# Rebalanced row-adder schedule and a reordered closing of the last tile's expert accumulation, with an early Sqrt on the scalar engine

A Trainium2 kernel in raw Bass, reviewed for correctness before it was run.

## The reference

~~~python
import math
import jax, jax.numpy as jnp
from jax import lax
import numpy as np
D_MODEL = 1024
BATCH = 1
SEQ = 512
DEPTH = 1
DEC_BATCH = 1
DEC_SEQ = 32
PAST_LEN = 512
CHUNK = 64
Q_BLOCK = 128
EPS = 1e-6
NEG = -1e30
H_A = 8
DK_A = 64
DV_A = 2 * DK_A
H_B = 8
DK_B = 64
DV_B = 64
N_BUCKETS = 32
MAX_DIST = 128
N_BRANCH = 2
N_KEYS = 128
N_EXPERTS = N_KEYS * N_KEYS
PEER_HEADS = 8
PEER_TOPK = 16
D_QUERY = 256
PEER_BLOCK = 256
QA_W = H_A * 2 * DK_A
KA_W = H_A * 2 * DK_A
VA_W = H_A * DV_A
QB_W = H_B * DK_B
KB_W = H_B * DK_B
VB_W = H_B * DV_B
F_W = H_B
G_W = N_BRANCH * D_MODEL
PROJ_WIDTH = QA_W + KA_W + VA_W + QB_W + KB_W + VB_W + F_W + G_W
kernel_name = "diff_fox_peer_streaming_encoder_step"
def _rmsnorm(x, g):
    xf = x.astype(jnp.float32)
    y = xf * lax.rsqrt(jnp.mean(xf * xf, axis=-1, keepdims=True) + EPS)
    return (y * g.astype(jnp.float32)).astype(x.dtype)
def _lambda_init(layer_idx):
    return 0.8 - 0.6 * math.exp(-0.3 * layer_idx)
def _t5_bucket(rel):
    half = N_BUCKETS // 2
    max_exact = half // 2
    ret = jnp.where(rel > 0, half, 0)
    n = jnp.abs(rel)
    nf = jnp.maximum(n, 1).astype(jnp.float32)
    large = max_exact + (jnp.log(nf / max_exact) / math.log(MAX_DIST / max_exact)
                         * (half - max_exact)).astype(jnp.int32)
    large = jnp.minimum(large, half - 1)
    return ret + jnp.where(n < max_exact, n, large)
def _blocks(a):
    b, t = a.shape[:2]
    return jnp.moveaxis(a.reshape((b, t // Q_BLOCK, Q_BLOCK) + a.shape[2:]), 1, 0)
def _unblocks(a):
    nb, b, qb = a.shape[:3]
    return jnp.moveaxis(a, 0, 1).reshape((b, nb * qb) + a.shape[3:])
def _diff_attn(q, k, v, qpos, kpos, rel_bias, lam):
    s = jnp.einsum("bqhmd,bkhmd->bhmqk", q, k).astype(jnp.float32) * (DK_A ** -0.5)
    bias = rel_bias.astype(jnp.float32)[_t5_bucket(kpos[None, :] - qpos[:, None])]
    bias = jnp.transpose(bias, (2, 0, 1))[None, :, None]
    mask = (kpos[None, :] // CHUNK) <= (qpos[:, None] // CHUNK)
    p = jax.nn.softmax(jnp.where(mask, s + bias, NEG), axis=-1)
    a = p[:, :, 0] - lam * p[:, :, 1]
    return jnp.einsum("bhqk,bkhd->bqhd", a.astype(v.dtype), v)
def _fox_attn(q, k, v, cq, ck, qpos, kpos):
    s = jnp.einsum("bqhd,bkhd->bhqk", q, k).astype(jnp.float32) * (DK_B ** -0.5)
    s = s + jnp.transpose(cq, (0, 2, 1))[..., :, None] - jnp.transpose(ck, (0, 2, 1))[..., None, :]
    mask = kpos[None, :] <= qpos[:, None]
    p = jax.nn.softmax(jnp.where(mask, s, NEG), axis=-1)
    return jnp.einsum("bhqk,bkhd->bqhd", p.astype(v.dtype), v)
def _peer(h, wq, subkeys, u, v):
    bsz, t, d = h.shape
    n = bsz * t
    pad = (-n) % PEER_BLOCK
    xt = jnp.pad(h.reshape(n, d), ((0, pad), (0, 0)))
    def block(xb):
        q = (xb @ wq).reshape(PEER_BLOCK, PEER_HEADS, 2, D_QUERY // 2)
        sc = jnp.einsum("nhpc,hpkc->nhpk", q, subkeys).astype(jnp.float32)
        s1, i1 = lax.top_k(sc[:, :, 0], PEER_TOPK)
        s2, i2 = lax.top_k(sc[:, :, 1], PEER_TOPK)
        cand = (s1[..., :, None] + s2[..., None, :]).reshape(PEER_BLOCK, PEER_HEADS, PEER_TOPK * PEER_TOPK)
        cidx = (i1[..., :, None] * N_KEYS + i2[..., None, :]).reshape(PEER_BLOCK, PEER_HEADS, PEER_TOPK * PEER_TOPK)
        top_s, pos = lax.top_k(cand, PEER_TOPK)
        eidx = jnp.take_along_axis(cidx, pos, axis=-1)
        g = jax.nn.softmax(top_s, axis=-1)
        ue = jnp.take(u, eidx, axis=0)
        act = jax.nn.gelu(jnp.einsum("nhkd,nd->nhk", ue, xb), approximate=False)
        ve = jnp.take(v, eidx, axis=0)
        return jnp.einsum("nhk,nhkd->nd", (g * act.astype(jnp.float32)).astype(ve.dtype), ve)
    out = lax.map(block, xt.reshape(-1, PEER_BLOCK, d))
    return out.reshape(-1, d)[:n].reshape(bsz, t, d)
def _layer(x, pos0, past, rel_bias, lambda_init, w_in, b_f, lam_q1, lam_k1, lam_q2, lam_k2,
           subln_g, w_pa, w_pb, w_o, norm1_g, norm2_g, peer_wq, peer_subkeys, peer_u, peer_v):
    bsz, t = x.shape[:2]
    h = _rmsnorm(x, norm1_g)
    z = jnp.einsum("btd,de->bte", h, w_in)
    widths = [QA_W, KA_W, VA_W, QB_W, KB_W, VB_W, F_W]
    cuts = []
    acc = 0
    for wdt in widths:
        acc += wdt
        cuts.append(acc)
    qa, ka, va, qb, kb, vb, fl, gl = jnp.split(z, cuts, axis=-1)
    qa = qa.reshape(bsz, t, H_A, 2, DK_A)
    ka = ka.reshape(bsz, t, H_A, 2, DK_A)
    va = va.reshape(bsz, t, H_A, DV_A)
    qb = qb.reshape(bsz, t, H_B, DK_B)
    kb = kb.reshape(bsz, t, H_B, DK_B)
    vb = vb.reshape(bsz, t, H_B, DV_B)
    logf = jax.nn.log_sigmoid((fl + b_f).astype(jnp.float32))
    gates = jax.nn.sigmoid(gl).reshape(bsz, t, N_BRANCH, D_MODEL)
    f32 = jnp.float32
    lam = (jnp.exp(jnp.sum(lam_q1.astype(f32) * lam_k1.astype(f32)))
           - jnp.exp(jnp.sum(lam_q2.astype(f32) * lam_k2.astype(f32))) + lambda_init)
    qpos = pos0 + jnp.arange(t, dtype=jnp.int32)
    if past is None:
        ka_all, va_all, kb_all, vb_all, logf_all = ka, va, kb, vb, logf
    else:
        pk_a, pv_a, pk_b, pv_b, plogf = past
        ka_all = jnp.concatenate([pk_a, ka], axis=1)
        va_all = jnp.concatenate([pv_a, va], axis=1)
        kb_all = jnp.concatenate([pk_b, kb], axis=1)
        vb_all = jnp.concatenate([pv_b, vb], axis=1)
        logf_all = jnp.concatenate([plogf.astype(f32), logf], axis=1)
    kpos = jnp.arange(ka_all.shape[1], dtype=jnp.int32)
    c_all = jnp.cumsum(logf_all, axis=1)
    cq = c_all[:, c_all.shape[1] - t:]
    def attend(qa_, qb_, cq_, qpos_):
        oa_ = _diff_attn(qa_, ka_all, va_all, qpos_, kpos, rel_bias, lam)
        ob_ = _fox_attn(qb_, kb_all, vb_all, cq_, c_all, qpos_, kpos)
        return oa_, ob_
    if past is None:
        oa, ob = lax.map(lambda a: attend(*a),
                         (_blocks(qa), _blocks(qb), _blocks(cq), qpos.reshape(-1, Q_BLOCK)))
        oa, ob = _unblocks(oa), _unblocks(ob)
    else:
        oa, ob = attend(qa, qb, cq, qpos)
    oa = _rmsnorm(oa, subln_g) * (1.0 - lambda_init)
    ya = jnp.einsum("bte,ed->btd", oa.reshape(bsz, t, VA_W), w_pa)
    yb = jnp.einsum("bte,ed->btd", ob.reshape(bsz, t, VB_W), w_pb)
    merged = gates[:, :, 0] * ya + gates[:, :, 1] * yb
    x = x + jnp.einsum("btd,de->bte", merged, w_o)
    x = x + _peer(_rmsnorm(x, norm2_g), peer_wq, peer_subkeys, peer_u, peer_v)
    return x, (ka, va, kb, vb, logf.astype(kb.dtype))
def setup_inputs(seed: int = 0) -> dict:
    key = jax.random.key(seed)
    ks = jax.random.split(key, 26)
    f32 = jnp.float32
    def nrm(k, shape, scale):
        return jax.random.normal(k, shape, f32) * scale
    return {
        "x_prompt": nrm(ks[0], (BATCH, SEQ, D_MODEL), 1.0),
        "x_sample": nrm(ks[1], (DEC_BATCH, DEC_SEQ, D_MODEL), 1.0),
        "cache_a_k": nrm(ks[2], (DEPTH, DEC_BATCH, PAST_LEN, H_A, 2, DK_A), 1.0),
        "cache_a_v": nrm(ks[3], (DEPTH, DEC_BATCH, PAST_LEN, H_A, DV_A), 1.0),
        "cache_b_k": nrm(ks[4], (DEPTH, DEC_BATCH, PAST_LEN, H_B, DK_B), 1.0),
        "cache_b_v": nrm(ks[5], (DEPTH, DEC_BATCH, PAST_LEN, H_B, DV_B), 1.0),
        "cache_b_logf": jax.nn.log_sigmoid(3.0 + nrm(ks[6], (DEPTH, DEC_BATCH, PAST_LEN, H_B), 0.5)),
        "rel_bias": nrm(ks[7], (N_BUCKETS, H_A), 0.5),
        "w_in": nrm(ks[8], (DEPTH, D_MODEL, PROJ_WIDTH), D_MODEL ** -0.5),
        "b_f": 3.0 + nrm(ks[9], (DEPTH, H_B), 0.5),
        "lam_q1": nrm(ks[10], (DEPTH, DK_A), 0.1),
        "lam_k1": nrm(ks[11], (DEPTH, DK_A), 0.1),
        "lam_q2": nrm(ks[12], (DEPTH, DK_A), 0.1),
        "lam_k2": nrm(ks[13], (DEPTH, DK_A), 0.1),
        "subln_g": 1.0 + nrm(ks[14], (DEPTH, DV_A), 0.05),
        "w_pa": nrm(ks[15], (DEPTH, VA_W, D_MODEL), VA_W ** -0.5),
        "w_pb": nrm(ks[16], (DEPTH, VB_W, D_MODEL), VB_W ** -0.5),
        "w_o": nrm(ks[17], (DEPTH, D_MODEL, D_MODEL), D_MODEL ** -0.5),
        "norm1_g": 1.0 + nrm(ks[18], (DEPTH, D_MODEL), 0.05),
        "norm2_g": 1.0 + nrm(ks[19], (DEPTH, D_MODEL), 0.05),
        "peer_wq": nrm(ks[20], (DEPTH, D_MODEL, PEER_HEADS * D_QUERY), D_MODEL ** -0.5),
        "peer_subkeys": nrm(ks[21], (DEPTH, PEER_HEADS, 2, N_KEYS, D_QUERY // 2), (D_QUERY // 2) ** -0.5),
        "peer_u": nrm(ks[22], (DEPTH, N_EXPERTS, D_MODEL), D_MODEL ** -0.5),
        "peer_v": nrm(ks[23], (DEPTH, N_EXPERTS, D_MODEL), PEER_HEADS ** -0.5),
        "final_g": 1.0 + nrm(ks[24], (D_MODEL,), 0.05),
    }
def reference(x_prompt, x_sample, cache_a_k, cache_a_v, cache_b_k, cache_b_v, cache_b_logf,
              rel_bias, w_in, b_f, lam_q1, lam_k1, lam_q2, lam_k2, subln_g, w_pa, w_pb, w_o,
              norm1_g, norm2_g, peer_wq, peer_subkeys, peer_u, peer_v, final_g):
    past_len = cache_a_k.shape[2]
    yp, ys = x_prompt, x_sample
    new_p, new_s = [], []
    for l in range(DEPTH):
        li = _lambda_init(l)
        lw = (w_in[l], b_f[l], lam_q1[l], lam_k1[l], lam_q2[l], lam_k2[l], subln_g[l], w_pa[l], w_pb[l],
              w_o[l], norm1_g[l], norm2_g[l], peer_wq[l], peer_subkeys[l], peer_u[l], peer_v[l])
        yp, ep = _layer(yp, 0, None, rel_bias, li, *lw)
        past = (cache_a_k[l], cache_a_v[l], cache_b_k[l], cache_b_v[l], cache_b_logf[l])
        ys, es = _layer(ys, past_len, past, rel_bias, li, *lw)
        new_p.append(ep)
        new_s.append(es)
    def stack(entries, i):
        return jnp.stack([e[i] for e in entries], axis=0)
    y_prompt = _rmsnorm(yp, final_g)
    y_sample = _rmsnorm(ys, final_g)
    return (y_prompt, y_sample,
            stack(new_p, 0), stack(new_p, 1), stack(new_p, 2), stack(new_p, 3), stack(new_p, 4),
            stack(new_s, 0), stack(new_s, 1), stack(new_s, 2), stack(new_s, 3), stack(new_s, 4))
_drawn_inputs = setup_inputs
def setup_inputs(seed=0):
    import zlib
    import numpy as np
    out = dict(_drawn_inputs(seed))
    spreads = {}
    factors = {'cache_b_logf': 4.621, 'lam_q1': 6.36}
    for name, (base, spread) in spreads.items():
        noise = np.random.default_rng([zlib.crc32(name.encode()), seed]).standard_normal(out[name].shape)
        drawn = base * np.exp(spread * noise) if base else spread * noise
        out[name] = __import__('jax').numpy.asarray(drawn.astype(out[name].dtype))
    for name, factor in factors.items():
        out[name] = (out[name] * factor).astype(out[name].dtype)
    return out
~~~

## The kernel before

This version passed the check below.

Parts that the change does not touch are left out, as marked.

~~~python
import math
from contextlib import ExitStack
import concourse.bass as bass
import numpy as np
from concourse import mybir
F32 = mybir.dt.float32
I32 = mybir.dt.int32
U32 = mybir.dt.uint32
ALU = mybir.AluOpType
ACT = mybir.ActivationFunctionType
AX = mybir.AxisListType
P = 128
D = 1024
KT = D // P
SEQ = 512
DEC = 32
PAST = 512
NTOK = SEQ + DEC
TILES = 5
HEADS = 8
DKA = 64
DVA = 128
DVB = 64
N_BUCKETS = 32
MAX_DIST = 128
CHUNK = 64
EPS = 1e-6
NEG = -1e30
LAMBDA_INIT = 0.8 - 0.6 * math.exp(-0.3 * 0)
TOPK = 16
WIDE_ROWS = 4
PAIRS = WIDE_ROWS * TOPK + (TOPK - WIDE_ROWS) * WIDE_ROWS
SLOTS = HEADS * TOPK
N_KEYS = 128
PC = 16
CW = 256
WBUFS = 3
RING = 8
BLOCK = 4
HALF = BLOCK // 2
DIAGS = 9
STAGES = 3
QK_SCALE = DKA ** -0.5
REL = 384
AREA = 5120
JOINT = 3
WIDE = P + DEC
SPLIT = (1,)
TOPS = [(t, half) for t in range(TILES) for half in range(2 if t in SPLIT or t == JOINT else 1)]
QA, KA, VA, QB, KB, VB, FL, GL = 0, 1024, 2048, 3072, 3584, 4096, 4608, 4616
PROJ = [("f", FL, 0)]
PROJ += [("qa", QA + c, c // P) for c in range(0, 1024, CW)]
PROJ += [("qb", QB + c, c // P) for c in range(0, 512, CW)]
Q_CHUNKS = len(PROJ)
# ... lines 55 to 59 left out
CHUNKS = len(PROJ)
GROUPS = [(0,), (1, 2, 3, 4)]
GATE_GROUPS = {2: (0, 1), 3: (2, 3, 4)}
QUERY_GROUPS = {4: (1,), 5: (2, 3, 4)}
KEPT, KEPT_Q = 3, 5
GATE_ITEMS = [i for i in range(CHUNKS) if PROJ[i][0] == "g"]
QUERY_ITEMS = [i for i in range(CHUNKS) if PROJ[i][0] in ("qa", "qb")]
GROUP_ITEMS = [i for i in range(CHUNKS) if PROJ[i][0] != "g"]
KEY_ITEMS = [i for i in GROUP_ITEMS if i not in QUERY_ITEMS]
EARLY = 3
Q_ASKED = KEY_ITEMS[EARLY + 2]
ZSTAGES = 4
FINISHED = 4
OPENING = 2
CLOSED = 1
# ... lines 75 to 80 left out
STEPS = [[v] for v in range(8)] + [[v, v + 1] for v in range(8, 16, 2)]
ATTEND, NORM_O, TURN_O = 1, 1 + len(STEPS) + 2, 2 + len(STEPS) + 2
YPROJ = TURN_O + 1
OPROJ = YPROJ + 4
NORM_X = OPROJ + 4
TURN_X = NORM_X + 1
QPROJ = TURN_X + 1
SCORE = QPROJ + 8
TOP = SCORE + 1
PIECES = TOP + 11
PACKS = 4
S_NORM, S_TURN = 1 + PACKS + 1, 2 + PACKS + 1
LATE_AT = {0: [2 + 3 * i // 2 for i in range(11)], 1: [2 + i for i in range(11)], 2: [14 + i for i in range(11)]}
# ... lines 94 to 97 left out
def weight_items(event):
    what, i, p = event
    if what == "project":
        return [("z", p - 1) if p else ("f", 0)]
    if what != "front":
        return []
    if YPROJ <= p < OPROJ:
        return [("pa", p - YPROJ), ("pb", p - YPROJ)]
    if OPROJ <= p < NORM_X:
        return [("o", p - OPROJ)]
    if QPROJ <= p < SCORE:
        return [("q", p - QPROJ)]
    return [("sk", 0)] if p == SCORE else []
def weight_of(event):
    what, i, p = event
    if what == "project":
        return 11.5 if i == 1 else 4.6
    if i == 2 and (YPROJ <= p < NORM_X or QPROJ <= p < SCORE):
        return 4.5 if p < OPROJ else 3.0 if p < NORM_X else 2.7
    if i == 2 and ATTEND <= p < NORM_O:
        return 4.4
    if i == JOINT or what == "sample":
        return 1.0
    if i == 1 and (YPROJ <= p < NORM_X or QPROJ <= p < SCORE):
        return 5.0 if p < OPROJ else 3.5 if p < NORM_X else 3.0
    if i == 1 and ATTEND <= p < NORM_O:
        return 4.4
    if p == 0:
        return 4.0
    if ATTEND <= p < NORM_O:
        return 5.0
    if p >= TOP:
        return 4.0 if i in SPLIT else 6.0
    if OPROJ <= p < NORM_X or QPROJ <= p < SCORE:
        return 1.8
    return 4.0 if p in (NORM_O, TURN_O, NORM_X, TURN_X) else 3.5
def wait_of(p):
    if ATTEND <= p < NORM_O or p >= TOP:
        return 5.0 if p < TOP else 4.0
    return 3.0 if p in (NORM_O, TURN_O, NORM_X, TURN_X) else 1.0
def spread(todo, cost, turns):
    total, done, n, out = sum(map(cost, todo)), 0.0, 0, []
    for b in range(turns):
        part = []
        while n < len(todo) and (b == turns - 1 or done < total * (b + 1) / turns):
            part.append(todo[n])
            done += cost(todo[n])
            n += 1
        out.append(part)
    return out
def make_plan():
    plan = [("norm_h", 0, 0), ("turn_h", 0, 0), ("lambdas", 0, 0)]
    for i in range(HEADS):
        plan += [("project", 0, GROUP_ITEMS[i]), ("toeplitz", i, 0)]
    behind = {0: [("bias", 0, 0)], 1: [("norm_h", 1, 0), ("load_x", 2, 0)], 6: [("turn_h", 1, 0), ("mask", 0, 0)]}
    for n, i in enumerate(GROUP_ITEMS[HEADS:]):
        plan += [("project", 0, i)] + behind.get(n, [])
    gates, queries, keys = ([("project", g, i) for i in items]
                            for g, items in ((2, GATE_ITEMS), (4, QUERY_ITEMS), (1, KEY_ITEMS[:EARLY])))
    beside_front = {NORM_O: queries[:1], NORM_X: queries[1:2],
                    TURN_O: [("norm_h", 2, 0), ("load_x", 3, 0)],
                    YPROJ: [("turn_h", 2, 0), ("norm_h", 3, 0), ("load_x", 4, 0)],
                    YPROJ + 1: [("turn_h", 3, 0), ("norm_h", 4, 0)],
# ... lines 161 to 167 left out
    for t in range(JOINT):
        ahead = [("project", 1, i) for i in KEY_ITEMS[EARLY:]] if t == 0 else []
        if t == 1:
            ahead = [("project", KEPT_Q, i) for i in QUERY_ITEMS] + [("project", KEPT, i) for i in GATE_ITEMS]
        ahead += [("front", t + 1, p) for p in range(YPROJ)]
        if t + 1 == JOINT:
            ahead += [("sample", TILES - 1, p) for p in range(S_TURN + 1)]
        ahead += [("front", t + 1, p) for p in range(YPROJ, PIECES)]
        late = OPENING if t else 0
        parts = [[]] * late + spread(ahead, weight_of, SLOTS // HALF - FINISHED - late)
        if t == 0:
            plan.append(parts[0].pop(0))
        for b in range(SLOTS // HALF):
            plan.append(("experts", t, b))
            if t == 1 and b == 0:
# ... lines 183 to 185 left out
            plan += parts[b] if b < len(parts) else []
            if t in SPLIT and b in LATE_AT[t]:
                plan.append(("late_top", t, LATE_AT[t].index(b)))
    for b in range(SLOTS // HALF):
        plan.append(("experts", JOINT, b))
        if b == CLOSED:
# ... lines 192 to 196 left out
        if b == 6:
            plan.append(("pack", TILES - 1, 0))
    for b in range(SLOTS // 4 // HALF):
        plan.append(("experts", TILES - 1, b))
        if b == CLOSED:
# ... lines 202 to 209 left out
    if kind in ("va", "vb"):
        return [GROUPS[g][j:j + 2] for j in range(0, len(GROUPS[g]), 2)]
    return [(0, 1)] if g in (0, 4) else [(0,), (1,)]
PLAN = make_plan()
UNITS, SAVES, SAVED_BY = {}, {}, []
_n = 0
for _what, _g, _i in PLAN:
    if _what == "project":
        UNITS[_g, _i], SAVES[_g, _i] = _n, len(SAVED_BY)
        _n += len(units_of(_g, _i))
        SAVED_BY += [_g] * len(units_of(_g, _i)) if PROJ[_i][0] in ("qa", "qb", "g") else []
        UNITS[_g, CHUNKS], SAVES[_g, CHUNKS] = _n, len(SAVED_BY)
WEIGHTS = [item for event in PLAN for item in weight_items(event)]
def landed_counts():
    count, out = [0] * WBUFS, []
    for n, _ in enumerate(WEIGHTS):
        count[n % WBUFS] += 16
        out.append(count[n % WBUFS])
    return out
LANDED = landed_counts()
def beside():
    out, stage, at = {}, "attend", None
    last = max(n for n, event in enumerate(PLAN) if event[0] == "front")
    for n, (what, i, p) in enumerate(PLAN):
        if what == "experts":
            at = (i, p)
            out[at] = "opening" if i and p < OPENING else stage if n < last else "nothing"
        elif at and what == "project":
            out[at] = stage = "project"
        elif at and what == "sample":
            out[at] = stage = "turn" if p >= S_NORM else "sample"
        elif at and what == "front":
            stage = "attend" if p < NORM_O else "route" if p >= TOP else "project"
            if p in (NORM_O, TURN_O, NORM_X, TURN_X):
                stage = "turn"
            out[at] = stage
            if p == PIECES - 1:
                stage = "nothing"
    return out
ON_VECTOR = {"sample": (0, 1, 3, 4, 6), "project": (0, 1, 2, 3, 4, 5, 6, 7), "attend": (1, 3, 6), "route": (), "turn": (), "nothing": (1, 4, 6),
             "opening": (0, 1, 2, 3, 4, 5, 6, 7)}
def adder_counts():
    counts, out, stage = {"tensor": 0, "vector": 0}, [], beside()
    for s in range(SLOTS * (TILES - 1) + SLOTS // 4):
        who = "vector" if s % 8 in ON_VECTOR[stage[s // SLOTS, s % SLOTS // HALF]] else "tensor"
        counts[who] += 1
        out.append((who, counts[who]))
    return out
ADDERS = adder_counts()
def maker_counts():
    counts, out, stage = {"scalar": 0, "vector": 0}, [], beside()
    for s, (adder, n) in enumerate(ADDERS):
        who = "scalar" if stage[s // SLOTS, s % SLOTS // HALF] == "route" else "vector"
        counts[who] += adder == "tensor"
        out.append((who, counts[who]))
    return out
MAKERS = maker_counts()
def v_adds(who, s):
    return max([count for name, count in ADDERS[:s] if name == who], default=0)
def bucket_table():
    half, exact = N_BUCKETS // 2, N_BUCKETS // 4
    rel = np.arange(REL) - 255
    n = np.abs(rel)
    nf = np.maximum(n, 1).astype(np.float32)
    large = exact + (np.log(nf / np.float32(exact)) / np.float32(math.log(MAX_DIST / exact))
                     * np.float32(half - exact)).astype(np.int32)
    bucket = np.where(rel > 0, half, 0) + np.where(n < exact, n, np.minimum(large, half - 1))
    hot = (np.arange(N_BUCKETS)[:, None] == bucket[None, :]).astype(np.float32)
    hot[half - 1] -= 1.0
    return hot
def decay_table():
    t = np.zeros((16, 12), np.float32)
    t[0:8, 0], t[8:16, 1] = -1.0, 1.0
    t[8:16, 2], t[0:8, 3] = 1.0, 1.0
    for r in range(16):
# ... lines 285 to 387 left out
def build(nc, d):
    with ExitStack() as ctx:
        def sb(name, shape, dt=F32):
            return ctx.enter_context(nc.sbuf_tensor(name, shape, dt))
        def sem(name):
            return ctx.enter_context(nc.semaphore(name))
        def psum(name, n):
            return ctx.enter_context(nc.psum_tensor(name, [P, n], F32))
# ... lines 396 to 437 left out
        F = sb("F", [P, AREA])
# ... lines 439 to 566 left out
        skew = nc.dram_tensor("skew", (HEADS, P * (REL + 1)), F32, kind="Internal").ap()
        zt_all = [nc.dram_tensor(f"zt{t}", (P, 28, rows_of(t)), F32, kind="Internal").ap() for t in (0, TILES - 1)]
        zt_mid = nc.dram_tensor("zt_mid", (TILES - 2, P, 28, P), F32, kind="Internal").ap()
        h_kept = nc.dram_tensor("h_kept", (P, KT, n2), F32, kind="Internal").ap()
        zt_joint = nc.dram_tensor("zt_joint", (P, 16, WIDE), F32, kind="Internal").ap()
# ... lines 572 to 610 left out
        def load_q(engine, t):
# ... lines 612 to 614 left out
            engine.dma_start(q_of(t), zt[t][:, 0:12, :]).then_inc(q_landed, 16)
        def slots_of(t):
            return SLOTS if t < 4 else SLOTS // 4
        @block.sync
# ... lines 619 to 675 left out
        def _(pool):
            nc.gpsimd.memset(ident[:, :], 0.0).then_inc(zeroed, 1)
            nc.gpsimd.memset(causal[:, :], 0.0).then_inc(zeroed, 1)
            nc.gpsimd.memset(sel32[:, :], 0.0).then_inc(zeroed, 1)
            nc.gpsimd.memset(spread_g[:, :, :], 0.0).then_inc(zeroed, 1)
            nc.gpsimd.iota(iota16[:, :], [[1, TOPK]], 0, channel_multiplier=0,
                           allow_small_or_imprecise_dtypes=True).then_inc(consts, 1)
            pool.wait_ge(zeroed, 4)
            for r in range(2):
# ... lines 685 to 690 left out
            for b in range(4):
                nc.gpsimd.affine_select(out=sel32[:, :], in_=sel32[:, :], compare_op=ALU.not_equal, fill=1.0,
                                        base=-DEC * b, pattern=[[-1, DEC]], channel_multiplier=1).then_inc(consts, 1)
                if b < 3:
                    pool.wait_ge(consts, 6 + b)
            def gather(k, a, slot, waits):
                for who, value in waits:
                    pool.wait_ge(who, value)
                if waits:
                    pool.sem_inc(slot_free, 1)
                pool.indirect_dma_start(
                    out=ring[:, slot, :], out_offset=None, in_=d["uv"],
                    in_offset=bass.IndirectOffsetOnAxis(ap=stage[:, a, k:k + 1], axis=0),
                ).then_inc(row_landed[slot], 16)
            def experts(t, b, h):
                s0 = SLOTS * t + BLOCK * b
# ... lines 707 to 714 left out
                if h == 0:
                    if q >= STAGES:
                        pool.wait_ge(dotted, s0 - BLOCK * (STAGES - 1))
                    nc.gpsimd.tensor_copy(stage[:, a, :], idx[:, t % 2, BLOCK * b:BLOCK * b + BLOCK]
                                          ).then_inc(staged[a], 1)
                    pool.wait_ge(staged[a], q // STAGES + 1)
                for k in range(HALF * h, HALF * h + HALF):
                    s = s0 + k
                    waits = []
                    if s >= RING:
                        who, count = ADDERS[s - RING]
                        waits = [(dotted, s - RING + 1), (adders[who], count)]
                    gather(k, a, s % RING, waits)
            for what, t, b in PLAN:
                if what == "experts":
                    experts(t, b // 2, b % 2)
        @block.scalar
        def _(act):
# ... lines 733 to 742 left out
            def rms_root_(rows, a, b):
                norms[0] += 1
                act.wait_ge(ssq_mean, norms[0])
                nc.scalar.activation(sstat[rows, a:b], sst[rows, a:b], ACT.Sqrt).then_inc(rms_root, 1)
            def toeplitz(h, _):
                act.wait_ge(toep_mm, h + 1)
# ... lines 749 to 787 left out
            def load_h(_, __):
                act.wait_ge(route_ready, turn_of(1) + 1)
                act.dma_start(hT2, h_kept).then_inc(h_landed, 16)
            def project(g, i):
                n = cols_of_group(g)
                kind, col, f0 = PROJ[i]
# ... lines 794 to 851 left out
            def load_past_logf():
                act.wait_ge(o_turned, 3 * JOINT + 3)
                for r in range(2):
                    act.dma_start(joint.flog[8 * r:8 * r + 8, 0:PAST], d["clfT"]).then_inc(clogf_landed, 16)
            def attend(t, s):
                nq, nk = rows_of(t), keys_of(t)
                for u in STEPS[s - 1] if 1 <= s <= len(STEPS) else ():
# ... lines 859 to 862 left out
                for v in STEPS[s] if s < len(STEPS) else ():
                    for n in score_tasks(v):
# ... lines 865 to 868 left out
                        nc.scalar.activation(fa(t).prob[0:nq, n % 4, 0:nk], score_bank(t, n)[0:nq, 0:nk], ACT.Exp,
                                             bias=nmax[0:nq, n:n + 1], accum_out=rsum[0:nq, n:n + 1]
                                             ).then_inc(exped, 1)
            def sample(p):
                t = TILES - 1
                if p == 0:
# ... lines 875 to 982 left out
                    act.wait_ge(g_shift, turn_of(t, 1) + 1)
                    nc.scalar.activation(tops[t, 1].gex, tops[t, 1].gsh, ACT.Exp).then_inc(g_exp, 1)
            def sample_top(i):
                if i == 10:
                    a = tops[TILES - 1, 0]
                    act.wait_ge(g_shift, turn_of(TILES - 1) + 1)
                    nc.scalar.activation(a.gex, a.gsh, ACT.Exp).then_inc(g_exp, 1)
            def gelu(slot, count):
                act.wait_ge(dotted, count)
                nc.scalar.activation(gel[:, slot:slot + 1], dots[:, slot:slot + 1], ACT.Gelu).then_inc(gelued, 1)
            def make_diag(t, s):
                slot, j, n = s % RING, s % SLOTS, ADDERS[s][1]
                made = MAKERS[s][1]
                act.wait_ge(gelued, s + 1)
                nc.scalar.activation(gelw[:, slot:slot + 1], gel[:, slot:slot + 1], ACT.Copy,
                                     scale=gw[:, t % 2, j:j + 1]).then_inc(gel_weighed, 1)
                if n > DIAGS:
                    act.wait_ge(v_added, n - DIAGS)
                act.wait_ge(gel_weighed, made)
                nc.scalar.activation(diag[:, (n - 1) % DIAGS, :], ident[:, :], ACT.Copy,
                                     scale=gelw[:, slot:slot + 1]).then_inc(diag_scaled, 1)
            def experts(t, b, h):
                s0 = SLOTS * t + BLOCK * b + HALF * h
                for s in range(s0, s0 + HALF):
                    gelu(s % RING, s + 1)
                for s in range(s0, s0 + HALF):
                    if ADDERS[s][0] == "tensor" and MAKERS[s][0] == "scalar":
                        make_diag(t, s)
            def finish(t):
                nq = rows_of(t)
                act.wait_ge(summed, t + 1)
                act.wait_ge(dotted, SLOTS * t + slots_of(t))
                rms_sum(xb[0:nq, t % 2, :], acc[0:nq, :], slice(0, nq), 8)
                rms_root_(slice(0, nq), 8, 9)
                act.wait_ge(y_ready, t + 1)
                out = d["o_y"][P * t:P * t + nq, :]
                act.dma_start(out, xb[0:nq, t % 2, :]).then_inc(y_saved, 16)
            load_x(0, 0)
            load_x(1, 0)
            act_stages = {"toeplitz": toeplitz, "bias": load_bias, "lambdas": lambdas, "load_x": load_x, "norm_h": norm_h, "turn_h": turn_h, "project": project, "front": front, "keep_h": keep_h, "load_h": load_h, "late_top": late_top}
            for what, t, p in PLAN:
                if what == "experts":
                    experts(t, p // 2, p % 2)
                elif what in act_stages:
                    act_stages[what](t, p)
                elif what == "sample":
                    sample(p)
                elif what == "sample_top":
                    sample_top(p)
                elif what == "pack":
                    pack_sample()
                elif what == "finish":
                    finish(t)
            act.wait_ge(kv_saved, 16 * 6)
            act.wait_ge(logf_saved, 16 * len(GROUPS))
            act.wait_ge(y_saved, 16 * TILES)
        @block.tensor
        def _(pe):
            item = [0]
            def next_w():
                n = item[0]
# ... lines 1044 to 1047 left out
            def spread_row(nq, row):
                for c, bank in enumerate((pt, po)):
                    last = nc.tensor.matmul(bank[0:nq, 0:512], spread_g[64:128, row, 0:nq],
                                            va[64:128, TILES - 1, c * 512:(c + 1) * 512], start=True, stop=True)
                return last
            def toeplitz(h, _):
# ... lines 1054 to 1056 left out
                if h >= 2:
                    pe.wait_ge(toep_copied, h - 1)
                nc.tensor.matmul((pt if h % 2 == 0 else po)[:, 0:REL], rbb[:, h, :], hot, start=True, stop=True
                                 ).then_inc(toep_mm, 1)
            def turn_h(t, _):
# ... lines 1062 to 1068 left out
                for half, bank in enumerate((pt, po)):
                    for k in range(4):
                        f = 4 * half + k
                        last = nc.tensor.transpose(bank[:, k * r:(k + 1) * r], xin[0:r, t % 2, f * P:(f + 1) * P],
                                                   ident[0:r, 0:r])
                    last.then_inc(h_turned, 1)
            def project(g, i):
                n = cols_of_group(g)
                kind, col, f0 = PROJ[i]
# ... lines 1078 to 1113 left out
                pe.sem_inc(w_used, 1)
            def attend(t, step_):
                nq, nk = rows_of(t), keys_of(t)
                cols = slice(0, nq)
# ... lines 1118 to 1158 left out
                tiles = range(nk // P)
                def turn(u):
                    if u < 8:
                        pe.wait_ge(merged_maps, 8 * t + u + 1)
# ... lines 1163 to 1198 left out
                for i in range(len(before)):
                    pv(before[i], i == 1)
            def sample(p):
                t = TILES - 1
                q = q_of(t)
# ... lines 1204 to 1223 left out
                def biases(step_):
# ... lines 1225 to 1245 left out
                    for m, s, r in halves:
# ... lines 1247 to 1249 left out
                        last.then_inc(scored, 1)
                def turn(u):
                    if u < 2:
                        pe.wait_ge(merged_maps, 8 * t + u + 1)
# ... lines 1254 to 1261 left out
                    for j in range(4):
                        nc.tensor.transpose(pt[:, j * P:(j + 1) * P], src[:, j * P:(j + 1) * P], ident[:, :])
                    nc.tensor.transpose(sample_tail(u)[0:DEC, 3 * P:4 * P], src[:, PAST:NTOK], ident[:, :]).then_inc(turned, 1)
                def pv(u):
                    pe.wait_ge(turn_stored, 16 * t + u + 1)
# ... lines 1267 to 1302 left out
            def front(t, p):
# ... lines 1304 to 1314 left out
                elif YPROJ <= p < OPROJ:
# ... lines 1316 to 1337 left out
                    pe.wait_ge(y_mm, 8 * t + 2 * c + 2)
                    pe.sem_inc(w_used, 1)
                elif OPROJ <= p < NORM_X:
                    if p == OPROJ:
# ... lines 1342 to 1352 left out
                    pe.wait_ge(o_mm, 4 * t + c + 1)
                    pe.sem_inc(w_used, 1)
                elif p == NORM_X:
                    if t == 0:
# ... lines 1357 to 1359 left out
                elif p == TURN_X:
                    pe.wait_ge(xb_ready, t + (2 if t == JOINT else 1))
                    for half, bank in enumerate((pt, po)):
                        for k in range(4):
                            f = 4 * half + k
                            last = nc.tensor.transpose(bank[:, k * nq:(k + 1) * nq],
                                                       xb[0:nq, t % 2, f * P:(f + 1) * P], ident[0:nq, 0:nq])
                        last.then_inc(xb_turned, 1)
                    if t == JOINT:
                        for f in range(KT):
                            last = nc.tensor.transpose(banks(t)[0][:, f * DEC:(f + 1) * DEC], xbs[:, f * P:(f + 1) * P],
                                                       ident[xs_rows, xs_rows])
                        last.then_inc(xb_turned, 1)
                elif QPROJ <= p < SCORE:
# ... lines 1374 to 1385 left out
                    pe.wait_ge(pq_mm, PC * t + 2 * c + 2)
                    pe.sem_inc(w_used, 1)
                elif p == SCORE:
                    subkT = next_w().rearrange("p a (b k) -> p (a b) k", b=2)
                    pe.wait_ge(pq_stored, PC * t + PC)
                    for q in range(4):
                        for k in range(4):
                            last = nc.tensor.matmul(banks(t)[q][0:nq, k * P:(k + 1) * P], fa(t).pqT[:, 4 * q + k, 0:nq],
                                                    subkT[:, 4 * q + k, :], start=True, stop=True)
                        last.then_inc(sc_mm, 1)
                    if t == JOINT:
                        for q in range(4):
                            for k in range(4):
                                last = nc.tensor.matmul(pt[DEC * q:DEC * q + DEC, k * P:(k + 1) * P],
                                                        fa(t).pqT[:, 4 * q + k, P:WIDE], subkT[:, 4 * q + k, :],
                                                        start=True, stop=True)
                        last.then_inc(sc_mm, 1)
                    pe.wait_ge(sc_mm, 4 * t + (5 if t == JOINT else 4))
                    pe.sem_inc(w_used, 1)
            def seed(t):
                nq = rows_of(t)
                if t:
                    pe.wait_ge(acc_read, t)
                else:
                    pe.wait_ge(sc_stored, 4)
                rows, row = (xs_rows, xs) if t > JOINT else (slice(0, P), x2[:, :])
                for c in range(2):
                    last = nc.tensor.matmul(acc[0:nq, c * 512:(c + 1) * 512], ident[rows, rows],
                                            row[:, c * 512:(c + 1) * 512], start=True, stop=False,
                                            skip_group_check=True)
                last.then_inc(seeded, 1)
            def add_v(t, slot, parity, maker, count):
                nq = rows_of(t)
                pe.wait_ge(diag_scaled if maker == "scalar" else coef_set, count)
                for c in range(2):
                    last = nc.tensor.matmul(acc[0:nq, c * 512:(c + 1) * 512], diag[:, parity, 0:nq],
                                            ring[:, slot, D + c * 512:D + (c + 1) * 512],
                                            start=False, stop=False, skip_group_check=True)
                last.then_inc(v_added, 1)
            def close(t):
                nq = rows_of(t)
                pick = ident if t < TILES - 1 else sel32
                pe.wait_ge(v_added_dve, v_adds("vector", SLOTS * t + slots_of(t)))
                for c in range(2):
                    last = nc.tensor.matmul(acc[0:nq, c * 512:(c + 1) * 512], pick[:, 0:nq],
                                            vsum[:, c * 512:(c + 1) * 512], start=False, stop=True,
                                            skip_group_check=True)
                last.then_inc(summed, 1)
                coming = min(t + 1, JOINT)
                pe.wait_ge(xbT_stored, 2 * coming + 2)
                if coming == JOINT:
                    pe.wait_ge(sc_stored, 4 * JOINT + 5)
                spread_row(nq, 1).then_inc(gf_spread, 1)
            def experts(t, b, h):
                for k in range(HALF * h, HALF * h + HALF):
                    s = SLOTS * t + BLOCK * b + k
                    who, n = ADDERS[s]
                    if who == "tensor":
                        add_v(t, s % RING, (n - 1) % DIAGS, *MAKERS[s])
                if b == slots_of(t) // BLOCK - 1 and h:
                    close(t)
            pe_stages = {"toeplitz": toeplitz, "turn_h": turn_h, "project": project, "front": front}
            held = None
            for what, t, p in PLAN:
                if what in ("experts", "finish") and held and not (what == "finish" and t < TILES - 1):
                    experts(*held)
                    held = None
                if what == "experts":
                    if t == 0 and p == 0:
                        seed(0)
                    held = (t, p // 2, p % 2)
                elif what == "finish" and t < TILES - 1:
                    seed(t + 1)
                elif what == "sample":
                    if p == S_TURN and held:
                        experts(*held)
                        held = None
                    sample(p)
                elif what in pe_stages:
                    if what == "front" and p in (NORM_O, TURN_O, TURN_X) and held:
                        experts(*held)
                        held = None
                    pe_stages[what](t, p)
        @block.vector
        def _(dve):
            steps = [0]
            def step(ins):
                steps[0] += 1
                ins.then_inc(dve_step, 1)
                dve.wait_ge(dve_step, steps[0])
            norms = [0]
            sums = [0]
            def rms_mean(rows, a, b, width, from_act=True):
                if from_act:
                    sums[0] += 1
# ... lines 1481 to 1483 left out
            def rms_invert(rows, a, b):
                norms[0] += 1
                dve.wait_ge(rms_root, norms[0])
                r, t = sstat[rows, a:b], newton[rows, 0:b - a]
                step(nc.vector.reciprocal(r, r))
                step(nc.vector.tensor_tensor(t, r, r, ALU.mult))
# ... lines 1490 to 1518 left out
            def turn_h(t, _):
                r = rows_of(t)
                rms_invert(slice(0, r), t, t + 1)
                nc.vector.tensor_scalar(xin[0:r, t % 2, :], xin[0:r, t % 2, :], sstat[0:r, t:t + 1], None, ALU.mult
                                        ).then_inc(x_normed, 1)
            def project(g, i):
                if g < len(GROUPS) and i == (KEY_ITEMS[1] if g else 1):
                    n = cols_of_group(g)
# ... lines 1527 to 1541 left out
            def open_attention(t):
# ... lines 1543 to 1553 left out
                for odd in range(2):
                    cq = cqry[:, tile_cols(t)].rearrange("p (o q) -> p o q", o=1).broadcast_to([16, HEADS // 2, nq])
                    pick = decay[:, 4 + 4 * odd:8 + 4 * odd].rearrange("p (h o) -> p h o", o=1).broadcast_to([16, HEADS // 2, nq])
                    nc.vector.tensor_tensor(foxq[32 * odd:32 * odd + 16, :, 0:nq], cq, pick, ALU.mult).then_inc(foxq_ready, 1)
            def attend(t, s, waiting):
                nq, nk = rows_of(t), keys_of(t)
                if s == 0:
# ... lines 1561 to 1584 left out
                for v in STEPS[s] if s < len(STEPS) else ():
                    for n in score_tasks(v):
                        dve.wait_ge(scored, 24 * t + n + 1)
                        nc.vector.tensor_reduce(nmax[0:nq, n:n + 1], score_bank(t, n)[0:nq, 0:nk], AX.X, ALU.max,
                                                negate=True).then_inc(maxed, 1)
            def sample(p):
                t = TILES - 1
                if p == 0:
# ... lines 1593 to 1643 left out
            def add_x(t, c):
# ... lines 1645 to 1649 left out
                if t == JOINT:
                    if c == 0:
                        dve.wait_ge(xs_landed, 16)
                    nc.vector.tensor_tensor(xs[:, cc], banks(t)[c][xs_rows, CW:2 * CW], xs[:, cc], ALU.add
                                            ).then_inc(x2_stored, 1)
            def max8(vals, src, count, half):
                for j in range(count):
                    last = nc.vector.max(vals(j)[:, 8 * half:8 * half + 8], src(j))
                step(last)
            def index8(vals, index, src, count, half):
                for j in range(count):
                    last = nc.vector.max_index(index(j)[:, 8 * half:8 * half + 8], vals(j)[:, 8 * half:8 * half + 8],
                                               src(j))
                step(last)
            def strike8(vals, src, count):
                for j in range(count):
                    last = nc.vector.match_replace(src(j), vals(j)[:, 0:8], src(j), -3.0e38)
                step(last)
            def top(t, i, half=0):
# ... lines 1669 to 1727 left out
                else:
# ... lines 1729 to 1731 left out
                    step(nc.vector.tensor_copy(idx[:, par, here], a.e12[:, 0, :]))
                    dve.wait_ge(g_exp, turn + 1)
                    gexp, part = a.gex, slice(sums_at, sums_at + heads)
                    step(nc.vector.tensor_reduce(sst[:, part], gexp, AX.X, ALU.add))
# ... lines 1736 to 1739 left out
            def front(t, p, waiting=None):
                nq = rows_of(t)
                if ATTEND <= p < NORM_O:
                    attend(t, p - ATTEND, waiting)
                elif p == NORM_O:
                    dve.wait_ge(o_stored, 16 * t + 16)
# ... lines 1746 to 1781 left out
                elif p >= TOP:
                    top(t, p - TOP)
            def dot(t, slot, landed):
                dve.wait_ge(row_landed[slot], landed)
                u = ring[:, slot, 0:D]
                nc.vector.tensor_tensor_reduce(out=u, in0=u, in1=xb[:, t % 2, :], scale=1.0, scalar=0.0,
                                               op0=ALU.mult, op1=ALU.add, accum_out=dots[:, slot:slot + 1]
                                               ).then_inc(dotted, 1)
            def weigh(t, slot, parity, g, gelus, adds):
                nq = rows_of(t)
                if adds is not None:
                    dve.wait_ge(v_added, adds)
                dve.wait_ge(gelued, gelus)
                pick = ident if t < TILES - 1 else sel32
                nc.vector.tensor_scalar(diag[:, parity, 0:nq], pick[:, 0:nq], gel[:, slot:slot + 1], g,
                                        ALU.mult, ALU.mult).then_inc(coef_set, 1)
            def add_v(t, slot, turn, g, gelus, coefs, adds):
                dve.wait_ge(gelued, gelus)
                c = coefd[:, turn:turn + 1]
                nc.vector.tensor_scalar(c, gel[:, slot:slot + 1], g, None, ALU.mult).then_inc(coefd_set, 1)
                dve.wait_ge(coefd_set, coefs)
                v = ring[:, slot, D:2 * D]
                if adds is None:
                    if t:
                        dve.wait_ge(summed, t)
                    last = nc.vector.tensor_scalar(vsum[:, :], v, c, None, ALU.mult)
                else:
# ... lines 1809 to 1832 left out
            def finish(t):
                nq = rows_of(t)
                rms_mean(slice(0, nq), 8, 9, D)
                rms_invert(slice(0, nq), 8, 9)
                dve.wait_ge(summed, t + 1)
                nc.vector.tensor_scalar(xb[0:nq, t % 2, :], acc[0:nq, :], sstat[0:nq, 8:9], None, ALU.mult
                                        ).then_inc(acc_read, 1)
# ... lines 1840 to 1868 left out
_OUTS = [("o_y", (NTOK, D)), ("o_kaT", (1024, NTOK)), ("o_kbT", (512, NTOK)), ("o_va", (NTOK, 1024)),
         ("o_vb", (NTOK, 512)), ("o_lfT", (HEADS, NTOK))]
def kernel(**inputs):
# ... lines 1872 to 1897 left out
    d = {n: nc.dram_tensor(f"in_{n}", v.shape, F32, kind="ExternalInput").ap() for n, v in a.items()}
    for name, shape in _OUTS:
        d[name] = nc.dram_tensor(name, shape, F32, kind="ExternalOutput").ap()
# ... lines 1901 to 1912 left out
~~~

## The change

The change shortens the kernel's tail. In the last tile the vector-summed part `vsum` is folded into `acc` before the final two expert rows, which now always go through the tensor engine, so the last row's `add_v` ends the accumulation and raises `summed`. The scalar engine runs a throwaway `Sqrt` before it waits for `summed`, so that the table switch overlaps the last adds. The plan also gives the top-k pieces of unsplit tiles more weight and treats sample work like attention when dividing rows between tensor and vector.

~~~diff
--- before.py
+++ after.py
@@ -126,9 +126,9 @@
         return 4.0
     if ATTEND <= p < NORM_O:
         return 5.0
     if p >= TOP:
-        return 4.0 if i in SPLIT else 6.0
+        return 4.0 if i in SPLIT else 8.5
     if OPROJ <= p < NORM_X or QPROJ <= p < SCORE:
         return 1.8
     return 4.0 if p in (NORM_O, TURN_O, NORM_X, TURN_X) else 3.5
 def wait_of(p):
@@ -236,23 +236,24 @@
             out[at] = "opening" if i and p < OPENING else stage if n < last else "nothing"
         elif at and what == "project":
             out[at] = stage = "project"
         elif at and what == "sample":
-            out[at] = stage = "turn" if p >= S_NORM else "sample"
+            out[at] = stage = "turn" if p >= S_NORM else "attend"
         elif at and what == "front":
             stage = "attend" if p < NORM_O else "route" if p >= TOP else "project"
             if p in (NORM_O, TURN_O, NORM_X, TURN_X):
                 stage = "turn"
             out[at] = stage
             if p == PIECES - 1:
                 stage = "nothing"
     return out
-ON_VECTOR = {"sample": (0, 1, 3, 4, 6), "project": (0, 1, 2, 3, 4, 5, 6, 7), "attend": (1, 3, 6), "route": (), "turn": (), "nothing": (1, 4, 6),
+ON_VECTOR = {"project": (0, 1, 2, 3, 4, 5, 6, 7), "attend": (1, 3, 6), "route": (), "turn": (), "nothing": (1, 4, 6),
              "opening": (0, 1, 2, 3, 4, 5, 6, 7)}
+ROWS = SLOTS * (TILES - 1) + SLOTS // 4
 def adder_counts():
     counts, out, stage = {"tensor": 0, "vector": 0}, [], beside()
-    for s in range(SLOTS * (TILES - 1) + SLOTS // 4):
-        who = "vector" if s % 8 in ON_VECTOR[stage[s // SLOTS, s % SLOTS // HALF]] else "tensor"
+    for s in range(ROWS):
+        who = "vector" if s % 8 in ON_VECTOR[stage[s // SLOTS, s % SLOTS // HALF]] and s < ROWS - HALF else "tensor"
         counts[who] += 1
         out.append((who, counts[who]))
     return out
 ADDERS = adder_counts()
@@ -1009,8 +1010,10 @@
                     if ADDERS[s][0] == "tensor" and MAKERS[s][0] == "scalar":
                         make_diag(t, s)
             def finish(t):
                 nq = rows_of(t)
+                if t == TILES - 1:
+                    step(nc.scalar.activation(sstat[0:nq, 15:16], ident[0:nq, 0:1], ACT.Sqrt))
                 act.wait_ge(summed, t + 1)
                 act.wait_ge(dotted, SLOTS * t + slots_of(t))
                 rms_sum(xb[0:nq, t % 2, :], acc[0:nq, :], slice(0, nq), 8)
                 rms_root_(slice(0, nq), 8, 9)
@@ -1413,37 +1416,44 @@
                     last = nc.tensor.matmul(acc[0:nq, c * 512:(c + 1) * 512], ident[rows, rows],
                                             row[:, c * 512:(c + 1) * 512], start=True, stop=False,
                                             skip_group_check=True)
                 last.then_inc(seeded, 1)
-            def add_v(t, slot, parity, maker, count):
+            def add_v(t, slot, parity, maker, count, ends=False):
                 nq = rows_of(t)
                 pe.wait_ge(diag_scaled if maker == "scalar" else coef_set, count)
                 for c in range(2):
                     last = nc.tensor.matmul(acc[0:nq, c * 512:(c + 1) * 512], diag[:, parity, 0:nq],
                                             ring[:, slot, D + c * 512:D + (c + 1) * 512],
-                                            start=False, stop=False, skip_group_check=True)
+                                            start=False, stop=ends, skip_group_check=True)
                 last.then_inc(v_added, 1)
+                if ends:
+                    pe.wait_ge(v_added, count)
+                    pe.sem_inc(summed, 1)
             def close(t):
                 nq = rows_of(t)
                 pick = ident if t < TILES - 1 else sel32
                 pe.wait_ge(v_added_dve, v_adds("vector", SLOTS * t + slots_of(t)))
                 for c in range(2):
                     last = nc.tensor.matmul(acc[0:nq, c * 512:(c + 1) * 512], pick[:, 0:nq],
-                                            vsum[:, c * 512:(c + 1) * 512], start=False, stop=True,
+                                            vsum[:, c * 512:(c + 1) * 512], start=False, stop=t < TILES - 1,
                                             skip_group_check=True)
-                last.then_inc(summed, 1)
+                if t < TILES - 1:
+                    last.then_inc(summed, 1)
                 coming = min(t + 1, JOINT)
                 pe.wait_ge(xbT_stored, 2 * coming + 2)
                 if coming == JOINT:
                     pe.wait_ge(sc_stored, 4 * JOINT + 5)
                 spread_row(nq, 1).then_inc(gf_spread, 1)
             def experts(t, b, h):
+                ends = b == slots_of(t) // BLOCK - 1 and h
+                if ends and t == TILES - 1:
+                    close(t)
                 for k in range(HALF * h, HALF * h + HALF):
                     s = SLOTS * t + BLOCK * b + k
                     who, n = ADDERS[s]
                     if who == "tensor":
-                        add_v(t, s % RING, (n - 1) % DIAGS, *MAKERS[s])
-                if b == slots_of(t) // BLOCK - 1 and h:
+                        add_v(t, s % RING, (n - 1) % DIAGS, *MAKERS[s], ends=s == ROWS - 1)
+                if ends and t < TILES - 1:
                     close(t)
             pe_stages = {"toeplitz": toeplitz, "turn_h": turn_h, "project": project, "front": front}
             held = None
             for what, t, p in PLAN:
~~~

## The check

The check is the build for the chip, then a run in the instruction-level simulator with its race detector on. The run must end, and the outputs must be finite and agree with the reference within bounds. The ways it can end:

A. it passes
B. a data race: two accesses to the same memory (SBUF, PSUM or DRAM) that nothing orders, a PSUM bank conflict among them
C. a semaphore race: a wait that different increments can meet, or an increment or clear that is not ordered with a wait and can change what the wait sees
D. deadlock or hang: instructions wait on each other for ever, whether the build finds the cycle, the simulator stops, or the run times out
E. NaN or inf turns up in an output or on the way
F. wrong values: finite, but they differ from the reference by more than the check allows
G. a read of memory that was never written or still holds another tile's data, or an access out of bounds
H. the build refuses the kernel: no space, an operand or instruction that the hardware rules do not allow, or a check of the builder such as low-precision accumulation
I. the chip stops the program with an error

## The review, before the run

**`acc` and `summed` on the last tile (highest risk).** PE writes `acc`. ACT reads it in `rms_sum(xb[0:nq, t % 2, :], acc[0:nq, :], ...)`, and DVE reads it in the `tensor_scalar` of `finish`. Both readers are ordered only by `wait_ge(summed, t + 1)`.

Before, `summed` was attached to the closing matmul. For tile 4 it is now raised by:

`pe.wait_ge(v_added, count)` then `pe.sem_inc(summed, 1)`

A `sem_inc` is a sequencer instruction. The Trainium skill, "PSUM — Partial Sum Buffer", says such an increment can fire while an earlier matmul is still in flight. So the wait must require the last matmul's own increment. Elsewhere the kernel does this, as in `pe.wait_ge(o_mm, 4 * t + c + 1)` before `pe.sem_inc(w_used, 1)`.

Here `count` comes from `*MAKERS[s]`. It is the ordinal among rows whose diagonal was made by that maker, and it is right for `coef_set` or `diag_scaled`. `v_added` counts every tensor add, whoever made the diagonal, so the needed value is `n = ADDERS[s][1]`.

The two agree only if no diagonal was made by the scalar engine. `maker_counts` gives `scalar` to every tensor row in stage "route", and `ON_VECTOR["route"]` is empty, so all rows of those turns qualify.
- For t = 1 the listed work totals roughly 290 over 58 turns, about 5 per turn.
- Eleven top-k pieces at 8.5 cover about 18 turns, or some 36 rows. Tiles 0 and 2 add more.
- The last row's stage is "nothing", so its maker is `vector`, and `count` is at least dozens below `n`.

Tile 4 has only 32 rows, so `count` may even be reached before tile 4 opens. The wait is already met when PE arrives.

PE dispatches the last two matmuls into `acc` and raises `summed` at once. ACT's other wait, `dotted`, says nothing about these two matmuls. Nothing orders the final matmul writes with the ACT and DVE reads, and they touch the same PSUM banks.

**`summed` counts.** Tiles 0 to 3 give four matmul increments, and the `sem_inc` gives the fifth. `seed(4)` waits `acc_read`, which follows `summed >= 4`, so the fifth cannot overtake the fourth. Safe.

**`close(4)` moved ahead.** It waits `v_added_dve` for all vector rows. Rows 542 and 543 are forced to tensor by `s < ROWS - HALF`, so no vector add follows it. Row 542 would otherwise be vector, since 542 % 8 = 6. DVE makes the last diagonals after its own adds and needs only older `v_added` values, so no cycle appears. `vsum` is complete when read.

**`pt`/`po` for `spread_row`.** It moves only ahead of two adds. The `v_added_dve` wait still covers a DVE add placed after `finish(3)`. Safe from the visible lines.

**Accumulation flags.** `seed` alone uses `start=True`. Every later matmul has `start=False`, and the last row alone has `stop=True`. Adding `vsum` two rows earlier changes only rounding order.

**Ring and diagonal reuse.** Pool, PE, ACT and DVE all read the rebuilt `ADDERS`, and all but Pool read `MAKERS`, so their counts move together. Removing the "sample" key matches the renamed stage.

**Plan.** The 8.5 weight affects the t = 1 spread, and order inside `ahead` is preserved. The last four turns stay free of spread work.

**Dummy Sqrt.** It writes `sstat[0:nq, 15:16]` and reads `ident`, which ACT already uses in `make_diag`. Whether `sstat` has 16 columns, and whether `step` exists in the scalar block, lies in omitted lines. Both look likely, since the vector block has the same helper.

**Least trusted place:** `pe.wait_ge(v_added, count)` in `add_v`. On a chip, the same fault could appear as wrong values in the last tile's `o_y`.

A 7%, B 78%, C 4%, D 2%, E 1%, F 3%, G 1%, H 4%, I 0%.

Forecast: B

## The result

The version failed with a data race.

~~~text
PsumBankConflict: PSUM bank conflict (core 0): Activation READ(acc) and the earlier PE WRITE(acc) both use PSUM bank 6, partitions 0-31, and nothing orders them: the earlier instruction is PE instruction #3730 and engine Activation is only synchronized with PE instructions through #3715. Two engines may not access one 2048-byte PSUM bank within the same 32-partition quadrant at the same time, reads included and whether or not their bytes overlap (here partitions 0-31 on PE and 0-31 on Activation): the bank is one single-ported RAM per partition and the hardware does not arbitrate. On trn2 the NEFF runs to completion and NRT reports TRAINIUM_NC_ERROR_TYPE_PSUM_COLLISION (NRT_EXEC_COMPLETED_WITH_ERR, code 1004), a colliding read can return corrupted data and a colliding Activation or DVE write is mostly dropped; measured for every pairing of a PE write, an Activation read or write and a DVE read or write in one block, clean across quadrants and across banks. Order the two with a semaphore wait, or put them on different banks. (neuron-cc's scheduler fences such pairs, in a pass concourse does not run; Tile serializes the accesses to each PSUM bank.)
Prior Instruction I-11980 :  PE Matmult wait:S[coef_set]>=199 out=[dt.float32@acc_set:[[1024, 32], [1, 512]]] in=[dt.float32@ring_set+15360:[[16384, 128], [1, 512]], dt.float32@diag_set+512:[[1152, 128], [1, 32]]] start_tensor_calc=False stop_tensor_calc=True tile_size=(128, 32) tile_position=(0, 0) 
Current Instruction I-6931 : ACT Activation wait:S[dotted]>=544 out=[dt.float32@xb_set:[[2048, 32], [1, 1024]], dt.float32@sst_set+8:[[16, 32], [1, 1]]] in=[dt.float32@acc_set:[[1024, 32], [1, 1024]], 0, 1, 0] func=ActivationFunctionType.Square  update:S[ssq_sum]++1
~~~

## The repair

A later version passed the same check. Against the failing version:

~~~diff
--- before.py
+++ after.py
@@ -1418,22 +1418,19 @@
                                             skip_group_check=True)
                 last.then_inc(seeded, 1)
             def add_v(t, slot, parity, maker, count, ends=False):
                 nq = rows_of(t)
                 pe.wait_ge(diag_scaled if maker == "scalar" else coef_set, count)
                 for c in range(2):
                     last = nc.tensor.matmul(acc[0:nq, c * 512:(c + 1) * 512], diag[:, parity, 0:nq],
                                             ring[:, slot, D + c * 512:D + (c + 1) * 512],
                                             start=False, stop=ends, skip_group_check=True)
-                last.then_inc(v_added, 1)
-                if ends:
-                    pe.wait_ge(v_added, count)
-                    pe.sem_inc(summed, 1)
+                last.then_inc(summed if ends else v_added, 1)
             def close(t):
                 nq = rows_of(t)
                 pick = ident if t < TILES - 1 else sel32
                 pe.wait_ge(v_added_dve, v_adds("vector", SLOTS * t + slots_of(t)))
                 for c in range(2):
                     last = nc.tensor.matmul(acc[0:nq, c * 512:(c + 1) * 512], pick[:, 0:nq],
                                             vsum[:, c * 512:(c + 1) * 512], start=False, stop=t < TILES - 1,
                                             skip_group_check=True)
                 if t < TILES - 1:
~~~

## Why

**The lines.** In the failing version, the last row's `add_v` ends with these lines:

`last.then_inc(v_added, 1)`
`if ends:`
`pe.wait_ge(v_added, count)`
`pe.sem_inc(summed, 1)`

`count` arrives through `*MAKERS[s]`. It is the row's place among the tensor rows whose diagonal came from the same maker. That makes it the right value for the wait at the top, `pe.wait_ge(diag_scaled if maker == "scalar" else coef_set, count)`. `v_added` counts something else: every tensor row, whichever engine made its diagonal. The matching ordinal there is `n = ADDERS[s][1]`. Each scalar-made row puts `count` one further below `n`.

**The message shows the two differ.** The prior instruction reads `ring_set+15360`. A ring row has 16384 elements over eight slots, so a slot has 2048, and 15360 = 7 · 2048 + 1024. That is the v half of slot 7, with c = 0. It carries `stop_tensor_calc=True`, which among the ring-reading adds only row `ROWS - 1` = 543 has, and 543 % 8 = 7.

Its wait is `S[coef_set]>=199`, so the maker is `vector` and `count` is 199. Its diagonal is at `diag_set+512`, which is index 4 of 128-wide diagonals. The call passes `(n - 1) % DIAGS` with `DIAGS = 9`, so n leaves remainder 5 when divided by 9. 199 leaves remainder 1. Hence n is not 199, and since a maker's count cannot exceed n, it is larger.

**Order of events.** The 199th increment of `v_added` comes from an earlier row. PE's wait on `v_added` does not need row 543's own increment, so `sem_inc` can raise `summed` to 5 while that row's matmuls are unfinished. ACT in `finish` waits for `summed` and for `dotted` at 544. DVE raises `dotted` after its dot product, which says nothing about row 543's matmul. ACT then starts the Square that reads `acc`. The checker finds ACT ordered only through PE #3715, while the write is #3730, in the same bank 6 and partitions 0-31.

The c = 1 matmul has the same gap. So has the later read of `acc` by DVE, which also relies on `summed`. The run reported only the first pair.

**The repair.** `last.then_inc(summed if ends else v_added, 1)`, together with dropping the wait and the `sem_inc`, is the whole cure. `summed` now rises when the last matmul into `acc` completes. PE matmuls complete in program order, so the c = 0 matmul and all earlier adds are covered too. This is real ordering, not silence.

The last row no longer increments `v_added`, and the waits shown do not miss it. Pool waits for row `s - RING`, at most 535. `make_diag` waits for `n - DIAGS`. The value that `weigh` on DVE waits for is set in omitted lines; the passing run shows that it does not miss the increment either.

Keeping the wait but using `n` in it would also make `sem_inc` follow the last matmul (not run).

**Lines with no part in it.** These are the early `Sqrt`, the removed "sample" entry, the `ROWS - HALF` clause and `close` moved ahead of the last rows; all stay in the passing version. The 8.5 weight can change how many rows fall in stage "route", and so how far `count` is from n, but any nonzero gap is enough.

**Not settled.** The value of n is not shown, nor how many rows ACT made. Which semaphore chain orders ACT through #3715 is also not shown.

## On a chip

Harm is possible on a chip. By the PSUM skill page, an ACT read that meets a PE write in one bank and quadrant raises `PSUM_COLLISION` (status 1004) and mostly returns wrong data, and the code also lets ACT read `acc` before the last row is added. No chip run is shown, so how often the two would meet is open.

## The review in hindsight

The review named the cause and the letter. The deciding step was to ask what each number counts: "`v_added` counts every tensor add, whoever made the diagonal, so the needed value is `n = ADDERS[s][1]`". It then asked whether any scalar-made row exists, and the empty `"route"` entry of `ON_VECTOR` beside the `"route"` test in `maker_counts` answered that for every turn in stage "route"; its estimate of the plan supplied such turns. It also closed the side doors by noting that `dotted` says nothing about the last matmuls.

The wait `S[coef_set]>=199` in the message confirms that the last row's maker is `vector`, as the review said. Its size for the gap, "at least dozens below `n`", rests on an estimate of the plan and is not confirmed: the message shows that n is above 199 and leaves remainder 5 when divided by 9, so the gap is at least 4, and no more than that. The argument did not need the size, since one scalar-made row is enough.

## What to carry to other kernels

When a completion signal moves from one instruction to another, check that the number waited for counts the same events as the semaphore. An ordinal within a proper subset can be too small for a semaphore that counts the whole set, and the wait can then be met by earlier work. On PE, whose matmuls complete in program order, attach the increment to the last producing matmul where possible; a standalone increment behind a wait is only as good as the value in that wait.
